# A change to a kernel

A Trainium2 kernel in raw Bass. Each change is traced through the code before it is run; then its result is given, and at the end why.

## The inputs

From the reference program:

~~~python
D_MODEL = 1024
BATCH = 1
SEQ = 512
DEPTH = 1
HEAD_DIM = 64
N_MIXERS = 4
GROUP_WIDTH = D_MODEL // N_MIXERS
N_GROUP_HEADS = GROUP_WIDTH // HEAD_DIM
BLOCK = 128
RMS_EPS = 1e-6
SWA_WINDOW = 128
SWA_KV_HEADS = N_GROUP_HEADS // 2
POOL_WINDOWS = (2, 4, 8, 16)
POOL_GROUP_CH = GROUP_WIDTH // len(POOL_WINDOWS)
CMP_LEN = 32
CMP_STRIDE = 16
SEL_BLOCK = 64
NSA_TOP_N = 16
NSA_WINDOW = 512
NSA_FORCE = 1e4
DN_CONV = 4
DN_CHUNK = 64
N_EXPERT_GROUPS = 4
EXPERTS_PER_GROUP = 4
EXPERT_TOP_K = 2
D_EXPERT = D_MODEL // 2
IN_SIZES = (GROUP_WIDTH, SWA_KV_HEADS * HEAD_DIM, SWA_KV_HEADS * HEAD_DIM,
            GROUP_WIDTH,
            GROUP_WIDTH, 6 * HEAD_DIM, 3 * N_GROUP_HEADS,
            3 * GROUP_WIDTH, GROUP_WIDTH, N_GROUP_HEADS, N_GROUP_HEADS)
IN_WIDTH = sum(IN_SIZES)
IN_OFFSETS = tuple(int(o) for o in np.cumsum(IN_SIZES)[:-1])
kernel_name = 'hybrid_parallel_heads_hier_moe'
F32 = jnp.float32
~~~

The reference program's inputs, by name, type and shape:

~~~text
x: float32 [1, 512, 1024]
c: float32 [1, 1024]
norm_mix: float32 [1, 1024]
norm_ffn: float32 [1, 1024]
final_norm: float32 [1024]
w_ada: float32 [1, 1024, 6144]
b_ada: float32 [1, 6144]
w_in: float32 [1, 1024, 2452]
w_out: float32 [1, 1024, 1024]
attn_sink: float32 [1, 4]
w_pool: float32 [1, 4, 64, 64]
pool_scale: float32 [1, 256]
cmp_pos: float32 [1, 2, 32, 64]
cmp_w1: float32 [1, 2, 2048, 64]
cmp_w2: float32 [1, 2, 64, 64]
conv_w: float32 [1, 4, 768]
a_log: float32 [1, 4]
dt_bias: float32 [1, 4]
dn_norm: float32 [1, 64]
w_route_group: float32 [1, 1024, 4]
b_route_group: float32 [1, 4]
w_route_expert: float32 [1, 1024, 16]
b_route_expert: float32 [1, 16]
w_gate: float32 [1, 4, 4, 1024, 512]
w_up: float32 [1, 4, 4, 1024, 512]
w_down: float32 [1, 4, 4, 512, 1024]
~~~

## The kernel

This version passes the check below. Parts that the changes do not touch are left out, as marked.

~~~python
from contextlib import ExitStack
import concourse.bass as bass
from concourse import mybir
F32 = mybir.dt.float32
BF16 = mybir.dt.bfloat16
I32 = mybir.dt.int32
U32 = mybir.dt.uint32
ALU = mybir.AluOpType
ACT = mybir.ActivationFunctionType
AX = mybir.AxisListType
P = 128
D = 1024
KT = D // P
S = 512
ST = S // P
HD = 64
H = 4
GW = 256
IN_SIZES = dict(aq=256, ak=128, av=128, pool=256, cq=256, ckv=384, cg=12, dqkv=768, dz=256, db=4, da=4)
OFF = {}
_o = 0
for _n, _w in IN_SIZES.items():
    OFF[_n] = _o
    _o += _w
IN_W = _o
CONV = 4
POOLW = (2, 4, 8, 16)
CMP_LEN, CMP_STRIDE = 32, 16
NCMP = (S - CMP_LEN) // CMP_STRIDE + 1
CH = 64
NCH = S // CH
G, EG = 4, 4
E = G * EG
F = 512
FT = F // P
EXTRA = 7
ROWS = (E + EXTRA) * P
EPS = 1e-6
NEG = -1e30
ZBA = 256 + 8
NTOK = ZBA
class Link:
    def __init__(self, eng, done):
        self.eng, self.done, self.n = eng, done, 0
    def __call__(self, ins):
        self.n += 1
        ins.then_inc(self.done, 1)
        self.eng.wait_ge(self.done, self.n)
def sbuf_map(nc):
    base = 16512
    ctx_tensors = {}
    def at(name, off, shape, dt=F32):
        n = 4 if dt in (F32, I32, U32) else 2
        for x in shape[1:]:
            n *= x
        assert base + off + n <= 229368, (name, off, n)
        ctx_tensors[name] = nc.alloc_sbuf_tensor_at(name, shape, dt, offset=base + off)
        spans.append((name, off, n))
        return off + (n + 31) // 32 * 32
    spans = []
    K = 1024
# ... lines 62 to 93 left out
    RX = R1 + 80 * K
# ... lines 95 to 99 left out
    RN = RX + 16 * K
# ... lines 101 to 109 left out
    RH = RN + 16 * K
# ... lines 111 to 179 left out
def build(nc, A, out):
    ctx = ExitStack()
    T = sbuf_map(nc)
# ... lines 183 to 197 left out
    cT, csil = stat("cT", KT), stat("csil", KT)
    mod = stat("mod", 48)
    A1, A2 = stat("A1", KT), stat("A2", KT)
    ss, rstd = stat("ss", ST), stat("rstd", ST)
    ss2, rstd2 = stat("ss2", ST), stat("rstd2", ST)
    sinkb, alogb, dtb = stat("sinkb", H), stat("alogb", H), stat("dtb", H)
# ... lines 204 to 219 left out
    PS = [ctx.enter_context(nc.psum_tensor(f"ps{i}", [P, 512], F32)) for i in range(8)]
    sems = {}
    dve_link, pool_link = [None], [None]
    def sem(name):
        if name not in sems:
            sems[name] = ctx.enter_context(nc.semaphore(name))
        return sems[name]
    W = T["win"]
    CC = (T["cc"], T["cc1"])
    idf, idb, cols = T["idf"], T["idb"], T["cols"]
    def in_cols(name, a=0, n=P):
        return lambda k: W[:, k, OFF[name] + a:OFF[name] + a + n]
    MOVED = {"aq": ((0, 0), (2, 1), (1, 2), (3, 3)), "ckv": ((2, 2), (4, 3), (3, 4), (5, 5))}
# ... lines 233 to 243 left out
    NI = len(items)
    PB = 6
    out_count = []
    seen = {"act": 0, "dve": 0}
    for it in items:
        seen[it[2]] += 1
        out_count.append((it[2], seen[it[2]]))
    ZBA_OUT = 6 + ST - 1
    GSUM = PS[6][:, 64:128]
    def bank_empty(eng, n):
        who, k = out_count[n]
        eng.wait_ge(sem("proj_out_" + who), k)
    def all_out(eng, n):
        for who in ("act", "dve"):
            k = max([c for w, c in out_count[:n + 1] if w == who])
            eng.wait_ge(sem("proj_out_" + who), k)
    def empty_item(eng, scalar, n):
# ... lines 261 to 271 left out
        elif name == "v":
            parts = [(T["va"][:, j, :], bank[:, 0:P]), (T["vsw"][:, j, :], bank[:, P:2 * P]),
                     (T["cg"][:, j, :], bank[:, 2 * P:2 * P + 12])]
        elif name != "ksw":
            dst = T[name][:, j, :]
        if name == "ksw":
            lo, hi = slice(0, HD), slice(HD, P)
            parts = [(T["kselT"][lo, 0, :], bank[lo, :]), (T["kselT"][hi, 0, :], bank[lo, :]),
                     (T["kwinT"][lo, 0, :], bank[hi, :]), (T["kwinT"][hi, 0, :], bank[hi, :])]
        elif name != "v":
            parts = [(dst, src)]
        for n_part, (d, s) in enumerate(parts):
            if scalar:
                ins = nc.scalar.activation(d, s, ACT.Copy, scale=scale)
            elif scale != 1.0:
                ins = nc.vector.tensor_scalar(d, s, scale, None, ALU.mult)
            else:
                ins = nc.vector.tensor_copy(d, s)
        ins.then_inc(signal, 1)
    HP_CHUNKS = 512 // P
    ada_v = A["w_ada"][0].rearrange("(p k) n -> p k n", k=KT)
    win_v = A["w_in"][0].rearrange("(k p) n -> p k n", p=P)
    WIN_GROUPS = [(OFF["dqkv"], OFF["dz"]), (OFF["dz"], IN_W), (OFF["ckv"], OFF["dqkv"]),
                  (OFF["cq"], OFF["ckv"]), (0, OFF["cq"])]
    GROUP_DMAS = (1, 1, 6, 1, 5)
    GROUP_OF = {"cin": 0, "zba": 1, "kcvT": 2, "ksw": 2, "cqT": 3, "aqT": 4, "akT": 4, "plT": 4, "v": 4}
    HPS = 12
    def ada_slot(n):
        if n == 2:
            return T["ada2"][:], sem("ada_in2"), 16
        slot = n if n < 2 else (n + 1) % 2
        return T["ada"][:, slot], sem(f"ada_in{slot}"), 16 * max(1, (n + 1) // 2)
    groups = [("swa", h) for h in range(H)]
    for pair in range(2):
        for kind in ("cmp", "sel", "win"):
            for h in (2 * pair, 2 * pair + 1):
                groups.append((kind, h))
    units = []
    for gi, (kind, h) in enumerate(groups):
        for i in range(ST):
            j0 = max(i - 1, 0) if kind == "swa" else 0
            nk = NCMP if kind == "cmp" else (i + 1 - j0) * P
            units.append((gi, kind, h, i, j0, nk))
    NU = len(units)
    SLOTS = NU // ST
    SCORE, PROB_T, YBANK = PS[5], PS[6], PS[7]
    BANK_DONE = {1: 0, 3: 1, 9: 4, 15: 5}
    def q_of(kind, h, i):
        tok = slice(i * P, (i + 1) * P)
        if kind == "swa":
            pb = HD * (h // 2)
            return T["aqT"][pb:pb + HD, h % 2, tok], pb
        pb = HD * (h % 2)
        return T["cqT"][pb:pb + HD, h // 2, tok], pb
# ... lines 326 to 343 left out
    def act_compress(act):
        act.wait_ge(sem("hid_mm"), 1)
        nc.scalar.activation(T["hid"][:, 0:NCMP], SCORE[:, 0:NCMP], ACT.Silu).then_inc(sem("hid"), 1)
    def dve_compress(dve):
        v = nc.vector
        dve.wait_ge(sem("kc_mm"), 1)
        v.tensor_copy(T["kc"][:, 0:NCMP], SCORE[:, HD:HD + NCMP])
        v.tensor_copy(T["vc"][0:NCMP, :], SCORE[0:NCMP, P:P + HD]).then_inc(sem("kc_out"), 1)
# ... lines 352 to 407 left out
    def dve_attention_start(dve):
        v = nc.vector
        v.tensor_scalar(nsink, sinkb, -1.0, None, ALU.mult).then_inc(sem("cnt"), 1)
        dve.wait_ge(sem("scalars"), 4)
        dve.wait_ge(sem("cnt"), 2)
    def dve_attention_step(dve, s):
        v = nc.vector
        link = dve_link[0]
# ... lines 416 to 448 left out
    def act_attention_step(act, s):
        a = nc.scalar
        if s < NU:
# ... lines 452 to 461 left out
            a.activation(T["pr"][:, s % 2, 0:nk], SCORE[:, 0:nk], ACT.Exp, bias=m,
                         accum_out=den[:, s % 2:s % 2 + 1]).then_inc(sem("exp"), 1)
        if 2 <= s < NU + 2:
            w = s - 2
# ... lines 466 to 477 left out
    def pe_pool_products(pe):
        t = nc.tensor
        pe.wait_ge(sem("pool_d"), 4)
        pe.wait_ge(sem("exp"), NU)
        for c in range(2):
            for b in range(2):
                pb = slice(HD * b, HD * b + HD)
                ins = t.matmul(PS[2 + 2 * c + b][pb, :], T["wpool"][pb, c, :], T["pd"][pb, c, :], start=True, stop=True)
        ins.then_inc(sem("pool_mm"), 1)
    def dve_pool_output(dve):
        v = nc.vector
        dve.wait_ge(sem("pool_mm"), 1)
        for c in range(2):
            for b in range(2):
                pb = slice(HD * b, HD * b + HD)
                v.tensor_scalar(T["yT"][pb, 2 + c, :], PS[2 + 2 * c + b][pb, :], cols[pb, 64 + c:65 + c], None,
                                ALU.mult).then_inc(sem("y_out"), 1)
    def act_dn_norm(act):
        act.wait_ge(sem("var"), 3)
        nc.scalar.activation(rso, sso, ACT.Sqrt).then_inc(sem("sd"), 1)
    def pool_compress(pool):
        g = nc.gpsimd
        all_out(pool, NI - 1)
        x = T["kcvT"][:, 0, :].rearrange("p (n l) -> p n l", l=CMP_STRIDE)
        for b in range(2):
            pos = cols[:, 91 + CMP_STRIDE * b:91 + CMP_STRIDE * (b + 1)]
            ins = g.tensor_tensor(T["kpos"][:, b, :].rearrange("p (n l) -> p n l", l=CMP_STRIDE), x,
                                  pos.unsqueeze(1).broadcast_to([P, S // CMP_STRIDE, CMP_STRIDE]), ALU.add)
        ins.then_inc(sem("kpos"), 1)
    def pool_windows(pool, n):
        g = nc.gpsimd
        link = pool_link[0]
# ... lines 510 to 527 left out
    xn2_d = nc.dram_tensor("xn2_rows", [S, D], F32).ap()
    yo_d = nc.dram_tensor("expert_rows", [ROWS, D], F32).ap()
# ... lines 530 to 532 left out
    NPAIR = E // 2
    def load_gate_up(q, e, b):
        for n, v in enumerate((wg_v, wu_v)):
            q.dma_start(gu[b][:, n], v[e]).then_inc(sem(f"gu_in{b}"), 16)
    def load_down(q, e, b):
        q.dma_start(dn[b][:], wd_v[e]).then_inc(sem(f"dn_in{b}"), 16)
    def sync_moe(sp):
# ... lines 540 to 546 left out
        for i in range(ST):
            if i == 3:
                sp.wait_ge(sem("oproj_mm"), ST)
                load_gate_up(sp, 1, 1)
            sp.wait_ge(sem("xn2"), i + 1)
            sp.dma_start(xn2_d[i * P:(i + 1) * P, :], T["xn2"][:, i % 2, :]).then_inc(sem(f"xn2_st{i % 2}"), 16)
        sp.dma_start(T["fnb"][:], A["final_norm"].partition_broadcast(P)).then_inc(sem("fn_in"), 16)
        with sp.Fori(0, NPAIR - 1) as j:
            for b in range(2):
# ... lines 556 to 565 left out
        for i in range(ST):
            sp.wait_ge(sem("final"), i + 1)
            sp.dma_start(out[0, i * P:(i + 1) * P, :], T["x2"][:, i, :]).then_inc(sem("out_st"), 16)
        sp.wait_ge(sem("out_st"), 16 * ST)
    def pe_rows(pe, n, b, came):
        pe.wait_ge(sem(f"xg_in{b}"), came)
        pe.wait_ge(sem("xgT_a"), n)
        pe.wait_ge(sem("xgT_d"), n)
        for k in range(KT):
            ins = nc.tensor.transpose(PS[6 + k // 4][:, (k % 4) * P:(k % 4 + 1) * P],
                                      T["xg"][:, b, k * P:(k + 1) * P], idf[:])
        ins.then_inc(sem("xg_tr"), 1)
    def pe_gate_up(pe, n, b, came):
        pe.wait_ge(sem(f"gu_in{b}"), came)
        pe.wait_ge(sem("xgT_a"), n + 1)
        pe.wait_ge(sem("xgT_d"), n + 1)
        for k in range(KT):
            for w in range(2):
                ins = nc.tensor.matmul(PS[2 * b + w][:, :], T["xgT"][:, k, :], gu[b][:, w, k, :], start=(k == 0),
                                       stop=(k == KT - 1))
        ins.then_inc(sem("gu_mm"), 1)
    def pe_hidden(pe, n, b):
        pe.wait_ge(sem("hidm"), n + 1)
        for f in range(FT):
            ins = nc.tensor.transpose(PS[2 * b][:, f * P:(f + 1) * P], T["hidm"][:, f * P:(f + 1) * P], idf[:])
        ins.then_inc(sem("hid_tr"), 1)
    def pe_down(pe, n, b, came, first=False):
        pe.wait_ge(sem("hidT"), n + 1)
        pe.wait_ge(sem(f"dn_in{b}"), came)
        if not first:
            pe.wait_ge(sem("yo_d"), n)
        for f in range(FT):
            for w in range(2):
                ins = nc.tensor.matmul(PS[4 + w][:, :], T["hidT"][:, f, :], dn[b][:, f, w * 512:(w + 1) * 512],
                                       start=(f == 0), stop=(f == FT - 1))
        ins.then_inc(sem("dn_mm"), 1)
    def act_rows(act, n):
        act.wait_ge(sem("xg_tr"), n + 1)
        for k in range(4):
            ins = nc.scalar.activation(T["xgT"][:, k, :], PS[6][:, k * P:(k + 1) * P], ACT.Identity,
                                       scale=A2[:, k:k + 1], bias=mod[:, 24 + k:25 + k])
        ins.then_inc(sem("xgT_a"), 1)
    def act_silu(act, n, b):
        act.wait_ge(sem("gu_mm"), n + 1)
        nc.scalar.activation(T["sg"][:], PS[2 * b][:, :], ACT.Silu).then_inc(sem("sg"), 1)
    def act_hidden(act, n, b):
        act.wait_ge(sem("hid_tr"), n + 1)
        nc.scalar.activation(T["hidT"][:].rearrange("p a b -> p (a b)"), PS[2 * b][:, :],
                             ACT.Copy).then_inc(sem("hidT"), 1)
    def act_output(act, n):
        act.wait_ge(sem("yo_d"), n + 1)
        act.dma_start(yo_d.rearrange("(t p) d -> t p d", p=P)[n], T["yo"][:]).then_inc(sem("yo_st"), 16)
    def dve_rows(dve, n):
        dve.wait_ge(sem("xg_tr"), n + 1)
        for k in range(4, KT):
            ins = nc.vector.tensor_scalar(T["xgT"][:, k, :], PS[7][:, (k - 4) * P:(k - 3) * P], A2[:, k:k + 1],
                                          mod[:, 24 + k:25 + k], ALU.mult, ALU.add)
        ins.then_inc(sem("xgT_d"), 1)
    def dve_product(dve, n, b):
        dve.wait_ge(sem("sg"), n + 1)
        nc.vector.tensor_tensor(T["hidm"][:], T["sg"][:], PS[2 * b + 1][:, :], ALU.mult).then_inc(sem("hidm"), 1)
    def dve_output(dve, n, first=False):
        dve.wait_ge(sem("dn_mm"), n + 1)
        if not first:
            dve.wait_ge(sem("yo_st"), n * 16)
        for w in range(2):
            c = slice(w * 512, (w + 1) * 512)
            ins = nc.vector.tensor_tensor(T["yo"][:, c], PS[4 + w][:, :], T["g2b"][:, c], ALU.mult)
        ins.then_inc(sem("yo_d"), 1)
    def extras(eng, body):
        eng.wait_ge(sem("route_i"), 1)
        n_extra = eng.value_load(T["route_i"][0:1, 0:1], min_val=0, max_val=EXTRA)
        for x in range(EXTRA):
            with eng.If(n_extra > x):
                body(x, E + x)
    Y_ORDER = (0, 1, 4, 5, 2, 3, 6, 7)
    def output_products(i, ks):
        for k in ks:
            for n in range(2):
                ins = nc.tensor.matmul(PS[2 * (i % 2) + n][:, :], T["yT"][:, k, i * P:(i + 1) * P],
                                       T["wout"][:, k, n * 512:(n + 1) * 512], start=(k == Y_ORDER[0]),
                                       stop=(k == Y_ORDER[-1]))
        return ins
    def pe_output_start(pe):
        pe.wait_ge(sem("wout_in"), 16)
        pe.wait_ge(sem("wT_out"), ST)
        pe.wait_ge(sem("o_out"), ST)
        pe.wait_ge(sem("y_att"), 4)
        output_products(0, Y_ORDER[:4])
        pe.wait_ge(sem("y_out"), 4)
        output_products(0, Y_ORDER[4:KT - 2])
    def pe_moe(pe):
        t = nc.tensor
        pe.wait_ge(sem("wr_in"), 64)
        pe.wait_ge(sem("y_out"), 6)
        pe.wait_ge(sem("y_att"), 4)
        for k in range(KT):
            t.matmul(PS[7][:, 80:100], mod[:, 24 + k:25 + k].broadcast_to([P, P]), T["wr"][:, k, :], start=(k == 0),
                     stop=(k == KT - 1))
        for i in range(ST + 1):
            if i < ST:
                if i >= 2:
                    pe.wait_ge(sem("x2"), i - 1)
                output_products(i, Y_ORDER if i else Y_ORDER[KT - 2:]).then_inc(sem("oproj_mm"), 1)
            if i >= 1:
                w = i - 1
                pe.wait_ge(sem("xn2"), w + 1)
                if w:
                    pe.wait_ge(sem("x2T"), 2 * w)
                for k in range(KT):
                    ins = t.transpose(PS[4 + k // 4][:, (k % 4) * P:(k % 4 + 1) * P],
                                      T["xn2"][:, w % 2, k * P:(k + 1) * P], idf[:])
                ins.then_inc(sem("x2_tr"), 1)
                pe.wait_ge(sem("x2T"), 2 * w + 2)
                pe.wait_ge(sem("wrA"), 1)
                lg = PS[7][:, w * 20:w * 20 + 20]
                for k in range(KT):
                    ins = t.matmul(lg, T["x2T"][:, k, :], T["wrA"][:, k, :], start=(k == 0), stop=(k == KT - 1))
                ins.then_inc(sem("logit_mm"), 1)
        pe.wait_ge(sem("chosen"), 1)
        ch = T["chosen"]
        rank = PS[6][:, 0:(ST + 1) * E]
        t.matmul(rank, T["before"][:], ch[:].rearrange("p i e -> p (i e)"), start=True, stop=False)
        for i in range(1, ST + 1):
# ... lines 690 to 714 left out
        def extra(x, n):
            pe_rows(pe, n, 0, 16 * (NPAIR + x + 1))
            pe_gate_up(pe, n, 0, 32 * (NPAIR + x + 1))
            pe_hidden(pe, n, 0)
            pe_down(pe, n, 0, 16 * (NPAIR + x + 1))
        extras(pe, extra)
    def pe_rows_first(pe):
        pe.wait_ge(sem("xg_in0"), 16)
        for k in range(KT):
            ins = nc.tensor.transpose(PS[6 + k // 4][:, (k % 4) * P:(k % 4 + 1) * P], T["xg"][:, 0, k * P:(k + 1) * P],
                                      idf[:])
        ins.then_inc(sem("xg_tr"), 1)
    def act_moe(act):
        a = nc.scalar
        for i in range(ST):
            act.wait_ge(sem("x2"), i + 1)
            if i:
                act.wait_ge(sem("ss"), ST + i)
            a.activation(T["sqs"][:], T["x2"][:, i, :], ACT.Square, accum_out=ss2[:, i:i + 1]).then_inc(sem("ss"), 1)
            act.wait_ge(sem("var"), 3 + i + 1)
            a.activation(rstd2[:, i:i + 1], ss2[:, i:i + 1], ACT.Sqrt).then_inc(sem("sd"), 1)
            act.wait_ge(sem("x2_tr"), i + 1)
            if i:
                act.wait_ge(sem("logit_mm"), i)
            for n in range(2):
                a.activation(T["x2T"][:, 4 * n:4 * n + 4, :].rearrange("p a b -> p (a b)"), PS[4 + n][:, :],
                             ACT.Copy).then_inc(sem("x2T"), 1)
        act.wait_ge(sem("exp_in"), 1)
        a.activation(T["eg"][:], T["eg"][:], ACT.Exp).then_inc(sem("exp_out"), 1)
        act.wait_ge(sem("exp_in"), 2)
        a.activation(T["ed"][:], T["ed"][:], ACT.Exp).then_inc(sem("exp_out"), 1)
        load_down(act, 1, 1)
        act_rows(act, 0)
        act_silu(act, 0, 0)
        act_rows(act, 1)
        with act.Fori(0, NPAIR - 1) as j:
            for n, b in ((j * 2 + 1, 1), (j * 2 + 2, 0)):
                act_hidden(act, n - 1, 1 - b)
                act_silu(act, n, b)
                act_rows(act, n + 1)
# ... lines 755 to 762 left out
        def extra(x, n):
            act_rows(act, n)
            act_silu(act, n, 0)
            act_hidden(act, n, 0)
            act_output(act, n)
        extras(act, extra)
        for i in range(ST):
            act.wait_ge(sem("x3"), i + 1)
            if i:
                act.wait_ge(sem("ss"), 2 * ST + i)
            a.activation(T["sqs"][:], T["x2"][:, i, :], ACT.Square, accum_out=ss[:, i:i + 1]).then_inc(sem("ss"), 1)
            act.wait_ge(sem("var"), 3 + ST + i + 1)
            a.activation(rstd[:, i:i + 1], ss[:, i:i + 1], ACT.Sqrt).then_inc(sem("sd"), 1)
    def dve_moe(dve):
        v = nc.vector
        link = dve_link[0]
        dve.wait_ge(sem("wr_in"), 64)
        v.tensor_tensor(T["wrA"][:], T["wr"][:], A2.unsqueeze(2).broadcast_to([P, KT, 20]),
                        ALU.mult).then_inc(sem("wrA"), 1)
        dve.wait_ge(sem("gb"), 4)
        for i in range(ST):
            dve.wait_ge(sem("oproj_mm"), i + 1)
            dve.wait_ge(sem("xr_in"), 16)
            for n in range(2):
                link(v.tensor_tensor(T["x2"][:, i, n * 512:(n + 1) * 512], PS[2 * (i % 2) + n][:, :],
                                     T["g1b"][:, n * 512:(n + 1) * 512], ALU.mult))
            v.tensor_tensor(T["x2"][:, i, :], T["x2"][:, i, :], T["xr"][:, i], ALU.add).then_inc(sem("x2"), 1)
            c = slice(i, i + 1)
            dve.wait_ge(sem("ss"), ST + i + 1)
            v.tensor_scalar(ss2[:, c], ss2[:, c], 1.0 / D, EPS, ALU.mult, ALU.add).then_inc(sem("var"), 1)
            dve.wait_ge(sem("sd"), 3 + i + 1)
            link(v.reciprocal(rstd2[:, c], rstd2[:, c]))
            if i >= 2:
                dve.wait_ge(sem("x2_tr"), i - 1)
                dve.wait_ge(sem(f"xn2_st{i % 2}"), 16)
            v.tensor_scalar(T["xn2"][:, i % 2, :], T["x2"][:, i, :], rstd2[:, c], None, ALU.mult).then_inc(sem("xn2"), 1)
        dve.wait_ge(sem("logit_mm"), ST)
        lg = T["lg"]
        link(v.memset(T["chosen"][:, ST, :], 0.0))
        link(v.tensor_tensor(T["rb"][:], T["rb"][:], PS[7][:, 80:100], ALU.add))
        link(v.tensor_tensor(lg[:], PS[7][:, 0:ST * 20].rearrange("p (i e) -> p i e", i=ST),
                             T["rb"][:].unsqueeze(1).broadcast_to([P, ST, 20]), ALU.add))
        rg, mx, t4, mn, jm = lg[:, :, 0:G], T["mx"][:], T["t4"][:], T["mn"][:], T["jm"][:]
        def wide(x, n=4):
            return x.unsqueeze(2).broadcast_to([P, ST, n])
        def top(src, first):
            link(v.tensor_reduce(mx, src, AX.X, ALU.max))
            link(v.tensor_tensor(t4, src, wide(mx), ALU.is_equal))
            link(v.tensor_tensor(t4, t4, jm.unsqueeze(1).broadcast_to([P, ST, 4]), ALU.mult))
            link(v.tensor_reduce(mn, t4, AX.X, ALU.min))
            link(v.tensor_tensor(first, jm.unsqueeze(1).broadcast_to([P, ST, 4]), wide(mn), ALU.is_equal))
        ohg, oh1, oh2, le, m1 = (T[n][:] for n in ("ohg", "oh1", "oh2", "le", "m1"))
        top(rg, ohg)
        v.tensor_tensor(T["eg"][:], rg, wide(mx), ALU.subtract).then_inc(sem("exp_in"), 1)
        e16 = T["e16"]
        e4 = e16[:].rearrange("p i (g e) -> p i g e", g=G)
        link(v.tensor_tensor(e4, lg[:, :, G:20].rearrange("p i (g e) -> p i g e", g=G),
                             ohg.unsqueeze(3).broadcast_to([P, ST, G, EG]), ALU.mult))
        link(v.tensor_reduce(le, e16[:].rearrange("p i (g e) -> p i e g", g=G), AX.X, ALU.add))
        top(le, oh1)
# ... lines 823 to 893 left out
        def extra(x, n):
            dve_rows(dve, n)
            dve_product(dve, n, 0)
            dve_output(dve, n)
# ... lines 898 to 900 left out
        for i in range(ST + 1):
# ... lines 902 to 910 left out
            c, x = slice(i, i + 1), T["x2"][:, i, :]
            dve.wait_ge(sem("ss"), 2 * ST + i + 1)
            v.tensor_scalar(ss[:, c], ss[:, c], 1.0 / D, EPS, ALU.mult, ALU.add).then_inc(sem("var"), 1)
            dve.wait_ge(sem("sd"), 3 + ST + i + 1)
            link(v.reciprocal(rstd[:, c], rstd[:, c]))
            v.scalar_tensor_tensor(x, x, rstd[:, c], T["fnb"][:], ALU.mult, ALU.mult).then_inc(sem("final"), 1)
# ... lines 917 to 922 left out
        def gather(n):
            g.indirect_dma_start(T["xg"][:, n % 2 if n < E else 0, :], None, xn2_d,
                                 at(ap=T["list"][:, n:n + 1], axis=0)).then_inc(
                sem(f"xg_in{n % 2 if n < E else 0}"), 16)
# ... lines 927 to 930 left out
        def extra(x, n):
            pool.wait_ge(sem("xg_tr"), n)
            gather(n)
            pool.wait_ge(sem("yo_st"), 16 * (n + 1))
# ... lines 935 to 941 left out
    def _(sp):
        def load_ada(n):
            if n >= 3:
                sp.wait_ge(sem("ada_used"), {3: 1, 4: 2}.get(n, n - 1))
            to, signal, _ = ada_slot(n)
            sp.dma_start(to, ada_v[:, :, n * 512:(n + 1) * 512]).then_inc(signal, 16)
        sp.dma_start(cT, A["c"][0].rearrange("(p k) -> p k", k=KT)).then_inc(sem("c_in"), 16)
        sp.dma_start(T["x"][:], A["x"][0].rearrange("(i p) d -> p i d", p=P)).then_inc(sem("x_in"), 16)
        for n in range(4):
            load_ada(n)
        for g, (a, b) in enumerate(WIN_GROUPS):
            moved = {0: "aq", OFF["ckv"]: "ckv"}.get(a)
            if moved:
                for f, to in MOVED[moved]:
                    f, to = a + HD * f, a + HD * to
                    sp.dma_start(W[:, :, to:to + HD], win_v[:, :, f:f + HD]).then_inc(sem(f"win_in{g}"), 16)
                if moved == "ckv":
                    sp.dma_start(W[:, :, a:a + P], win_v[:, :, a:a + P]).then_inc(sem(f"win_in{g}"), 16)
                a += IN_SIZES[moved]
            sp.dma_start(W[:, :, a:b], win_v[:, :, a:b]).then_inc(sem(f"win_in{g}"), 16)
        sp.wait_ge(sem("xT"), KT)
        for name, o in (("g1b", 2 * D), ("g2b", 5 * D)):
            sp.dma_start(T[name][:], A["b_ada"][0, o:o + D].partition_broadcast(P)).then_inc(sem("gb_in"), 16)
        for n in range(4, HPS):
            load_ada(n)
        sp.wait_ge(sem("proj_mm"), NI)
        w1v = A["cmp_w1"][0].rearrange("b (l d) e -> b d l e", d=HD)
        sp.dma_start(T["w1"][0:HD], w1v[0]).then_inc(sem("w1_in"), 16)
        sp.dma_start(T["w1"][HD:P], w1v[1]).then_inc(sem("w1_in"), 16)
        sp.dma_start(T["w2"][0:HD], A["cmp_w2"][0, 0]).then_inc(sem("w1_in"), 16)
        sp.dma_start(T["w2"][HD:P], A["cmp_w2"][0, 1]).then_inc(sem("w1_in"), 16)
        sp.wait_ge(sem("kc_out"), 1)
        sp.dma_start(T["wout"][:], A["w_out"][0].rearrange("(k p) n -> p k n", p=P)).then_inc(sem("wout_in"), 16)
        sync_moe(sp)
    @block.gpsimd
    def _(pool):
        link = pool_link[0] = Link(pool, sem("pool_step"))
        g = nc.gpsimd
        def select(t, pattern, base, cm, fill, op=ALU.is_ge):
            link(g.affine_select(out=t, in_=t, pattern=pattern, compare_op=op, fill=fill, base=base,
                                 channel_multiplier=cm))
        for t in (idf[:], idb[:]):
            link(g.memset(t, 0.0))
            select(t, [[-1, P]], 0, 1, 1.0, ALU.not_equal)
# ... lines 986 to 1027 left out
            g.tensor_scalar(T["hT"][:, k, :], T["hT"][:, k, :], A1[:, k:k + 1], mod[:, k:k + 1],
                            ALU.mult, ALU.add).then_inc(sem("hT_pool"), 1)
        link(g.memset(T["zero"][:], 0.0))
        for x in range(EXTRA):
            r = (E + x) * P
            g.dma_start(yo_d[r:r + P, :].rearrange("p (a b) -> p a b", b=P),
                        T["zero"][:].unsqueeze(1).broadcast_to([P, D // P, P])).then_inc(sem("yo_zero"), 16)
        pool.wait_ge(sem("dtok_out"), 6)
        for n in range(2):
# ... lines 1037 to 1040 left out
        def sl_decays(i):
            if i >= 1:
                pool.wait_ge(sem("dec_mm"), i)
            g.tensor_tensor(T["asl"][:], T["sl"][:].unsqueeze(1).broadcast_to([P, H, P]),
                            ga[:, i, :].unsqueeze(2).broadcast_to([P, H, P]), ALU.mult).then_inc(sem("asl"), 1)
        for i in range(ST):
            def scaled(dst, src, col):
                o = T[dst][:, i, :].rearrange("p (h d) -> p h d", h=H)
                x = T["dtok"][:, i, src * GW:(src + 1) * GW].rearrange("p (h d) -> p h d", h=H)
                return g.tensor_tensor(o, x, col.unsqueeze(2).broadcast_to([P, H, HD]), ALU.mult)
# ... lines 1051 to 1059 left out
            for lv in range(1, 6):
                pool.wait_ge(sem("low"), i + 1)
                if lv >= 3:
                    pool.wait_ge(sem("y_mm"), 5 * i + lv - 2)
                elif i >= 1:
                    pool.wait_ge(sem("y_mm"), 5 * i)
                g.tensor_tensor(CC[lv % 2][:], T["low"][:], T["lev"][:, lv].unsqueeze(1).broadcast_to([P, H, P]),
                                ALU.mult).then_inc(sem("cc"), 1)
            pool_windows(pool, i)
        pool_moe(pool)
    @block.scalar
    def _(act):
        link = Link(act, sem("act_step"))
        a = nc.scalar
        rows = T["small"]
        q = sem("small_in")
        act.dma_start(T["small"][0:48, :], A["b_ada"][0].rearrange("(r c) -> r c", c=P)).then_inc(q, 16)
        act.dma_start(T["small"][48:56, :], A["norm_mix"][0].rearrange("(r c) -> r c", c=P)).then_inc(q, 16)
        act.dma_start(T["small"][56:64, :], A["norm_ffn"][0].rearrange("(r c) -> r c", c=P)).then_inc(q, 16)
        act.dma_start(T["small"][64:66, :], A["pool_scale"][0].rearrange("(r c) -> r c", c=P)).then_inc(q, 16)
        act.dma_start(T["small"][66:90, :], A["conv_w"][0].rearrange("j (r c) -> (j r) c", c=P)).then_inc(q, 16)
        for b in range(2):
            act.dma_start(T["small"][90:91, HD * b:HD * b + HD], A["dn_norm"]).then_inc(q, 16)
            act.dma_start(T["small"][91:123, HD * b:HD * b + HD], A["cmp_pos"][0, b]).then_inc(q, 16)
        for n, (t, name) in enumerate(((sinkb, "attn_sink"), (alogb, "a_log"), (dtb, "dt_bias"))):
            act.dma_start(t, A[name][0].partition_broadcast(P)).then_inc(sem("bc_in"), 16)
        for b in range(2):
            act.dma_start(T["wpool"][HD * b:HD * b + HD],
                          A["w_pool"][0].rearrange("(c b) i o -> b i c o", b=2)[b]).then_inc(sem("bc_in"), 16)
        act.dma_start(T["wr"][:, :, 0:G], A["w_route_group"][0].rearrange("(k p) e -> p k e", p=P)).then_inc(sem("wr_in"), 16)
        act.dma_start(T["wr"][:, :, G:20], A["w_route_expert"][0].rearrange("(k p) e -> p k e", p=P)).then_inc(sem("wr_in"), 16)
        act.dma_start(T["rb"][:, 0:G], A["b_route_group"][0].partition_broadcast(P)).then_inc(sem("wr_in"), 16)
        act.dma_start(T["rb"][:, G:20], A["b_route_expert"][0].partition_broadcast(P)).then_inc(sem("wr_in"), 16)
        act.wait_ge(sem("c_in"), 16)
        a.activation(csil, cT, ACT.Silu).then_inc(sem("csil"), 1)
        for i in range(ST):
            act.wait_ge(sem("x_in"), 16)
            if i:
                act.wait_ge(sem("ss"), i)
            a.activation(T["hT"][:, 0:2, :].rearrange("p a b -> p (a b)"), T["x"][:, i, :], ACT.Square,
                         accum_out=ss[:, i:i + 1]).then_inc(sem("ss"), 1)
        act.wait_ge(sem("var"), 1)
        a.activation(rstd, ss, ACT.Sqrt).then_inc(sem("sd"), 1)
        for k in range(KT):
            act.wait_ge(sem("xT"), k + 1)
            a.activation(T["hT"][:, k, :], PS[k % 4][:, :], ACT.Copy).then_inc(sem("xT_out"), 1)
        def silu_conv(c):
            act.wait_ge(sem("conv_done"), c + 1)
            a.activation(T["cout"][:, c % 2, :], T["cout"][:, c % 2, :], ACT.Silu).then_inc(sem("conv_silu"), 1)
        for n in range(NI):
            if items[n][2] == "act":
                act.wait_ge(sem("proj_mm"), n + 1)
                empty_item(act, True, n)
            if 2 <= n < 8:
                silu_conv(n - 2)
            if n == ZBA_OUT:
                all_out(act, ZBA_OUT)
                act.wait_ge(sem("bc_in"), 80)
                zb = T["zba"]
                a.activation(beta, zb[:, :, GW:GW + H], ACT.Sigmoid).then_inc(sem("scalars"), 1)
                a.activation(zb[:, :, 0:GW], zb[:, :, 0:GW], ACT.Silu).then_inc(sem("scalars"), 1)
                a.activation(negA, alogb, ACT.Exp).then_inc(sem("scalars"), 1)
            if n == ZBA_OUT + 1:
                act.wait_ge(sem("sp_abs"), 1)
# ... lines 1124 to 1126 left out
            if n == ZBA_OUT + 4:
                act.wait_ge(sem("sq_sum"), 2)
                act.wait_ge(sem("var"), 2)
                a.activation(rqk, sqk, ACT.Sqrt).then_inc(sem("sd"), 1)
                act.wait_ge(sem("g_mm"), 1)
                a.activation(egc.rearrange("p a b -> p (a b)"), GSUM[:, 0:16], ACT.Exp)
# ... lines 1133 to 1172 left out
    GB = {4: ("g1b", 0), 5: ("g1b", 1), 10: ("g2b", 0), 11: ("g2b", 1)}
    @block.vector
    def _(dve):
        v = nc.vector
        link = dve_link[0] = Link(dve, sem("dve_step"))
        def ada_sum(n):
            o = T[f"acc{n % 2}"][:]
            piece, signal, came = ada_slot(n)
            dve.wait_ge(signal, came)
            if n >= 2:
                dve.wait_ge(sem("ada_mm"), n - 1)
            link(v.tensor_scalar(o, piece[:, 0, :], csil[:, 0:1], None, ALU.mult))
            for k in range(1, KT):
                ins = v.scalar_tensor_tensor(o, piece[:, k, :], csil[:, k:k + 1], o, ALU.mult, ALU.add)
                if k < KT - 1:
                    link(ins)
            ins.then_inc(sem("ada_used"), 1)
        dve.wait_ge(sem("csil"), 1)
        ada_sum(0)
        dve.wait_ge(sem("ss"), ST)
        v.tensor_scalar(ss, ss, 1.0 / D, EPS, ALU.mult, ALU.add).then_inc(sem("var"), 1)
        dve.wait_ge(sem("sd"), 1)
        link(v.reciprocal(rstd, rstd))
        for i in range(ST):
# ... lines 1197 to 1209 left out
            v.tensor_scalar(T["hT"][:, k, :], T["hT"][:, k, :], A1[:, k:k + 1], mod[:, k:k + 1],
                            ALU.mult, ALU.add).then_inc(sem("hT_dve"), 1)
        for b in range(2):
            dve.wait_ge(sem("xT"), KT)
            v.memset(T["cin"][:, b, 0:CONV], 0.0).then_inc(sem("cin_pad"), 1)
        dve.wait_ge(sem("masks"), 2)
        v.reciprocal(poolrec, poolrec).then_inc(sem("cnt"), 1)
# ... lines 1217 to 1229 left out
        def log_decays_in():
            all_out(dve, ZBA_OUT)
            dve.wait_ge(sem("bc_in"), 80)
            za = T["zba"][:, :, GW + H:GW + 2 * H]
            link(v.tensor_tensor(sp1, za, dtb.unsqueeze(1).broadcast_to([P, ST, H]), ALU.add))
            v.scalar_tensor_tensor(sp2, sp1, -1.0, sp1, ALU.mult, ALU.min).then_inc(sem("sp_abs"), 1)
        def log_decays():
            dve.wait_ge(sem("sp_ln"), 1)
            link(v.scalar_tensor_tensor(sp1, sp1, 0.0, sp2, ALU.max, ALU.add))
            dve.wait_ge(sem("scalars"), 3)
            v.scalar_tensor_tensor(ga, sp1, -1.0, negA.unsqueeze(1).broadcast_to([P, ST, H]), ALU.mult,
                                   ALU.mult).then_inc(sem("ga"), 1)
        def square_sums():
            dve.wait_ge(sem("qk_sq"), 2)
            for n in range(2):
                v.tensor_reduce(sqk[:, :, 4 * n:4 * n + 4], T["sq"][:, n].rearrange("p i (h d) -> p i h d", h=H),
                                AX.X, ALU.add).then_inc(sem("sq_sum"), 1)
            dve.wait_ge(sem("sq_sum"), 2)
            v.tensor_scalar(sqk, sqk, 1e-6, None, ALU.add).then_inc(sem("var"), 1)
        rq, rk = rqk[:, :, 0:4], rqk[:, :, 4:8]
        def token_scales():
            dve.wait_ge(sem("sd"), 2)
            link(v.reciprocal(rqk, rqk))
            link(v.tensor_scalar(rq, rq, 0.125, None, ALU.mult))
            dve.wait_ge(sem("g_exp"), 1)
            dve.wait_ge(sem("scalars"), 1)
            link(v.tensor_tensor(rqe, rq, egc, ALU.mult))
            link(v.tensor_tensor(rkd, rk, kdec, ALU.mult))
            link(v.tensor_tensor(rkbe, rk, egc, ALU.mult))
            v.tensor_tensor(rkbe, rkbe, beta, ALU.mult).then_inc(sem("d_scales"), 1)
# ... lines 1260 to 1296 left out
        def flat(t):
            return t[:].rearrange("p a b -> p (a b)")
        def output_squares(i):
            dve.wait_ge(sem("o_out"), i + 1)
            o = T["osb"][:, i, :]
            link(v.tensor_tensor(T["qd"][:, i, :], o, o, ALU.mult))
            link(v.tensor_reduce(sso[:, i, :], T["qd"][:, i, :].rearrange("p (h d) -> p h d", h=H), AX.X, ALU.add))
            link(v.tensor_tensor(o, o, T["zba"][:, i, 0:GW], ALU.mult))
        for i in range(ST):
# ... lines 1306 to 1320 left out
            link(v.scalar_tensor_tensor(tt[:], low[:], -1.0, T["lev"][:, 0].unsqueeze(1).broadcast_to([P, H, P]),
                                        ALU.mult, ALU.mult))
            v.tensor_tensor(tt[:], tt[:], idf[:].unsqueeze(1).broadcast_to([P, H, P]), ALU.add).then_inc(sem("tt"), 1)
            dve.wait_ge(sem("kk_mm"), 2 * i + 2)
            v.tensor_tensor(flat(T["dec"]), PS[3][:, :], flat(T["dec"]), ALU.mult).then_inc(sem("intra"), 1)
# ... lines 1326 to 1359 left out
        output_squares(ST - 1)
        v.tensor_scalar(sso, sso, 1.0 / HD, EPS, ALU.mult, ALU.add).then_inc(sem("var"), 1)
        dve_pool_output(dve)
        dve.wait_ge(sem("sd"), 3)
        link(v.reciprocal(rso, rso))
        for i in range(ST):
            o = T["osb"][:, i, :].rearrange("p (h d) -> p h d", h=H)
            v.tensor_tensor(o, o, rso[:, i, :].unsqueeze(2).broadcast_to([P, H, HD]), ALU.mult).then_inc(sem("o_tok"), 1)
        for c in range(2):
            dve.wait_ge(sem("o_tr"), c + 1)
# ... lines 1370 to 1372 left out
    def _(pe):
        t = nc.tensor
        pe.wait_ge(sem("ident"), 2)
        for k in range(KT):
# ... lines 1377 to 1379 left out
            for i in range(ST):
                ins = t.transpose(PS[k % 4][:, i * P:(i + 1) * P], T["xn"][:, i, k * P:(k + 1) * P], idf[:])
            ins.then_inc(sem("xT"), 1)
        pe.wait_ge(sem("small_in"), 16 * 9)
        t.transpose(PS[7][:, 0:123], T["small"][0:123, :], idf[0:123, 0:123]).then_inc(sem("small_tr"), 1)
        def ada(hp):
            pe.wait_ge(sem("ada_used"), hp + 1)
            acc = T[f"acc{hp % 2}"][:]
            if hp in GB:
                if hp > 4:
                    pe.wait_ge(sem("gb"), {5: 1, 10: 2, 11: 3}[hp])
                ins = t.matmul(PS[7][:, :], T["ones"][:], acc, start=True, stop=True)
            else:
                for c in range(HP_CHUNKS):
                    ins = t.matmul(PS[6][:, 4 * hp + c:4 * hp + c + 1], acc[:, c * P:(c + 1) * P],
                                   T["ones"][:, 0:1], start=True, stop=True)
            ins.then_inc(sem("ada_mm"), 1)
        for hp in range(4):
            ada(hp)
        for n, (name, j, _) in enumerate(items):
            pe.wait_ge(sem(f"win_in{GROUP_OF[name]}"), 16 * GROUP_DMAS[GROUP_OF[name]])
            if n == 0:
                pe.wait_ge(sem("hT_dve"), KT // 2)
                pe.wait_ge(sem("hT_pool"), KT // 2)
            if n >= PB:
                bank_empty(pe, n - PB)
            bank = PS[n % PB]
            if name in ("zba", "v"):
                tok = slice(j * P, (j + 1) * P)
                if name == "zba":
                    cuts = [(bank[:, 0:ZBA], lambda k: W[:, k, OFF["dz"]:OFF["dz"] + ZBA])]
                else:
                    cuts = [(bank[:, 0:P], in_cols("av")), (bank[:, P:2 * P], in_cols("ckv", 4 * HD)),
                            (bank[:, 2 * P:2 * P + 12], in_cols("cg", 0, 12))]
                for o, w in cuts:
                    for k in range(KT):
                        ins = t.matmul(o, T["hT"][:, k, tok], w(k), start=(k == 0), stop=(k == KT - 1))
            else:
                w = {"cin": in_cols("dqkv", P * j), "kcvT": in_cols("ckv"), "ksw": in_cols("ckv", 2 * HD),
                     "cqT": in_cols("cq", P * j), "aqT": in_cols("aq", P * j), "akT": in_cols("ak"),
                     "plT": in_cols("pool", P * j)}[name]
                for k in range(KT):
                    ins = t.matmul(bank[:, :], w(k), T["hT"][:, k, :], start=(k == 0), stop=(k == KT - 1))
# ... lines 1423 to 1556 left out
_NAMES = ["x", "c", "norm_mix", "norm_ffn", "final_norm", "w_ada", "b_ada", "w_in", "w_out", "attn_sink", "w_pool",
          "pool_scale", "cmp_pos", "cmp_w1", "cmp_w2", "conv_w", "a_log", "dt_bias", "dn_norm", "w_route_group",
          "b_route_group", "w_route_expert", "b_route_expert", "w_gate", "w_up", "w_down"]
def kernel(**inputs):
# ... lines 1561 to 1565 left out
    for name in _NAMES:
        a = np.ascontiguousarray(inputs[name])
        arrays["in_" + name] = a
        views[name] = nc.dram_tensor("in_" + name, a.shape, mybir.dt.from_np(a.dtype), kind="ExternalInput").ap()
    out = nc.dram_tensor("out_y", (1, S, D), F32, kind="ExternalOutput").ap()
# ... lines 1571 to 1574 left out
~~~

## The check

Each version is built for the chip and then run in the instruction-level simulator with its race detector on. The run must end, and the outputs must be finite and agree with the reference within bounds. A version can fail by a data race, a semaphore race, a deadlock, NaN or inf, wrong values, a read of memory that it has not written, or a refusal by the build. The simulator fills memory that was never written with NaN and refuses most reads of bytes that still belong to an earlier tile.

## Change 1, to the kernel above

~~~diff
--- before.py
+++ after.py
@@ -293,7 +293,7 @@
     win_v = A["w_in"][0].rearrange("(k p) n -> p k n", p=P)
     WIN_GROUPS = [(OFF["dqkv"], OFF["dz"]), (OFF["dz"], IN_W), (OFF["ckv"], OFF["dqkv"]),
                   (OFF["cq"], OFF["ckv"]), (0, OFF["cq"])]
-    GROUP_DMAS = (1, 1, 6, 1, 5)
+    GROUP_DMAS = (3, 1, 6, 1, 5)
     GROUP_OF = {"cin": 0, "zba": 1, "kcvT": 2, "ksw": 2, "cqT": 3, "aqT": 4, "akT": 4, "plT": 4, "v": 4}
     HPS = 12
     def ada_slot(n):
@@ -669,12 +669,12 @@
                 output_products(i, Y_ORDER if i else Y_ORDER[KT - 2:]).then_inc(sem("oproj_mm"), 1)
             if i >= 1:
                 w = i - 1
-                pe.wait_ge(sem("xn2"), w + 1)
+                pe.wait_ge(sem("x2"), w + 1)
                 if w:
                     pe.wait_ge(sem("x2T"), 2 * w)
                 for k in range(KT):
                     ins = t.transpose(PS[4 + k // 4][:, (k % 4) * P:(k % 4 + 1) * P],
-                                      T["xn2"][:, w % 2, k * P:(k + 1) * P], idf[:])
+                                      T["x2"][:, w, k * P:(k + 1) * P], idf[:])
                 ins.then_inc(sem("x2_tr"), 1)
                 pe.wait_ge(sem("x2T"), 2 * w + 2)
                 pe.wait_ge(sem("wrA"), 1)
@@ -731,14 +731,14 @@
             if i:
                 act.wait_ge(sem("ss"), ST + i)
             a.activation(T["sqs"][:], T["x2"][:, i, :], ACT.Square, accum_out=ss2[:, i:i + 1]).then_inc(sem("ss"), 1)
-            act.wait_ge(sem("var"), 3 + i + 1)
-            a.activation(rstd2[:, i:i + 1], ss2[:, i:i + 1], ACT.Sqrt).then_inc(sem("sd"), 1)
             act.wait_ge(sem("x2_tr"), i + 1)
             if i:
                 act.wait_ge(sem("logit_mm"), i)
             for n in range(2):
                 a.activation(T["x2T"][:, 4 * n:4 * n + 4, :].rearrange("p a b -> p (a b)"), PS[4 + n][:, :],
                              ACT.Copy).then_inc(sem("x2T"), 1)
+            act.wait_ge(sem("var"), 3 + i + 1)
+            a.activation(rstd2[:, i:i + 1], ss2[:, i:i + 1], ACT.Sqrt).then_inc(sem("sd"), 1)
         act.wait_ge(sem("exp_in"), 1)
         a.activation(T["eg"][:], T["eg"][:], ACT.Exp).then_inc(sem("exp_out"), 1)
         act.wait_ge(sem("exp_in"), 2)
@@ -793,15 +793,16 @@
             dve.wait_ge(sem("sd"), 3 + i + 1)
             link(v.reciprocal(rstd2[:, c], rstd2[:, c]))
             if i >= 2:
-                dve.wait_ge(sem("x2_tr"), i - 1)
                 dve.wait_ge(sem(f"xn2_st{i % 2}"), 16)
             v.tensor_scalar(T["xn2"][:, i % 2, :], T["x2"][:, i, :], rstd2[:, c], None, ALU.mult).then_inc(sem("xn2"), 1)
         dve.wait_ge(sem("logit_mm"), ST)
         lg = T["lg"]
         link(v.memset(T["chosen"][:, ST, :], 0.0))
         link(v.tensor_tensor(T["rb"][:], T["rb"][:], PS[7][:, 80:100], ALU.add))
-        link(v.tensor_tensor(lg[:], PS[7][:, 0:ST * 20].rearrange("p (i e) -> p i e", i=ST),
-                             T["rb"][:].unsqueeze(1).broadcast_to([P, ST, 20]), ALU.add))
+        for i in range(ST):
+            ins = v.scalar_tensor_tensor(lg[:, i, :], PS[7][:, i * 20:(i + 1) * 20], rstd2[:, i:i + 1], T["rb"][:],
+                                         ALU.mult, ALU.add)
+        link(ins)
         rg, mx, t4, mn, jm = lg[:, :, 0:G], T["mx"][:], T["t4"][:], T["mn"][:], T["jm"][:]
         def wide(x, n=4):
             return x.unsqueeze(2).broadcast_to([P, ST, n])
@@ -958,6 +959,10 @@
                 if moved == "ckv":
                     sp.dma_start(W[:, :, a:a + P], win_v[:, :, a:a + P]).then_inc(sem(f"win_in{g}"), 16)
                 a += IN_SIZES[moved]
+            if g == 0:
+                for a in range(a, b - 2 * P, 2 * P):
+                    sp.dma_start(W[:, :, a:a + 2 * P], win_v[:, :, a:a + 2 * P]).then_inc(sem("win_in0"), 16)
+                a += 2 * P
             sp.dma_start(W[:, :, a:b], win_v[:, :, a:b]).then_inc(sem(f"win_in{g}"), 16)
         sp.wait_ge(sem("xT"), KT)
         for name, o in (("g1b", 2 * D), ("g2b", 5 * D)):
@@ -1071,7 +1076,8 @@
     def _(act):
         link = Link(act, sem("act_step"))
         a = nc.scalar
-        rows = T["small"]
+        act.wait_ge(sem("c_in"), 16)
+        a.activation(csil, cT, ACT.Silu).then_inc(sem("csil"), 1)
         q = sem("small_in")
         act.dma_start(T["small"][0:48, :], A["b_ada"][0].rearrange("(r c) -> r c", c=P)).then_inc(q, 16)
         act.dma_start(T["small"][48:56, :], A["norm_mix"][0].rearrange("(r c) -> r c", c=P)).then_inc(q, 16)
@@ -1081,6 +1087,12 @@
         for b in range(2):
             act.dma_start(T["small"][90:91, HD * b:HD * b + HD], A["dn_norm"]).then_inc(q, 16)
             act.dma_start(T["small"][91:123, HD * b:HD * b + HD], A["cmp_pos"][0, b]).then_inc(q, 16)
+        for i in range(ST):
+            act.wait_ge(sem("x_in"), 16)
+            if i:
+                act.wait_ge(sem("ss"), i)
+            a.activation(T["hT"][:, 0:2, :].rearrange("p a b -> p (a b)"), T["x"][:, i, :], ACT.Square,
+                         accum_out=ss[:, i:i + 1]).then_inc(sem("ss"), 1)
         for n, (t, name) in enumerate(((sinkb, "attn_sink"), (alogb, "a_log"), (dtb, "dt_bias"))):
             act.dma_start(t, A[name][0].partition_broadcast(P)).then_inc(sem("bc_in"), 16)
         for b in range(2):
@@ -1090,14 +1102,6 @@
         act.dma_start(T["wr"][:, :, G:20], A["w_route_expert"][0].rearrange("(k p) e -> p k e", p=P)).then_inc(sem("wr_in"), 16)
         act.dma_start(T["rb"][:, 0:G], A["b_route_group"][0].partition_broadcast(P)).then_inc(sem("wr_in"), 16)
         act.dma_start(T["rb"][:, G:20], A["b_route_expert"][0].partition_broadcast(P)).then_inc(sem("wr_in"), 16)
-        act.wait_ge(sem("c_in"), 16)
-        a.activation(csil, cT, ACT.Silu).then_inc(sem("csil"), 1)
-        for i in range(ST):
-            act.wait_ge(sem("x_in"), 16)
-            if i:
-                act.wait_ge(sem("ss"), i)
-            a.activation(T["hT"][:, 0:2, :].rearrange("p a b -> p (a b)"), T["x"][:, i, :], ACT.Square,
-                         accum_out=ss[:, i:i + 1]).then_inc(sem("ss"), 1)
         act.wait_ge(sem("var"), 1)
         a.activation(rstd, ss, ACT.Sqrt).then_inc(sem("sd"), 1)
         for k in range(KT):
@@ -1397,7 +1401,8 @@
         for hp in range(4):
             ada(hp)
         for n, (name, j, _) in enumerate(items):
-            pe.wait_ge(sem(f"win_in{GROUP_OF[name]}"), 16 * GROUP_DMAS[GROUP_OF[name]])
+            group = GROUP_OF[name]
+            pe.wait_ge(sem(f"win_in{group}"), 16 * (GROUP_DMAS[group] if group else j // 2 + 1))
             if n == 0:
                 pe.wait_ge(sem("hT_dve"), KT // 2)
                 pe.wait_ge(sem("hT_pool"), KT // 2)
~~~

### Trace

1. The hunks, in the order of the diff.
   - (a) `GROUP_DMAS` entry 0 becomes 3; it concerns `win_in0`.
   - (b) `pe_moe`: the transposes read `T["x2"][:, w, ...]` and wait on `x2`, no longer on `xn2`; banks PS[4] and PS[5].
   - (c) `act_moe`: the `var` wait and the Sqrt into `rstd2` move behind the `x2T` copies.
   - (d) `dve_moe`: the `x2_tr` wait goes; the logits become four `scalar_tensor_tensor` on PS[7], `rstd2`, `rb`.
   - (e) sync queue: group 0 of `w_in` is split into 256-column DMAs on `win_in0`.
   - (f) scalar queue: `rows` goes; the Silu of `cT` and the four Squares move earlier.
   - (g) PE: the item wait becomes `16 * (GROUP_DMAS[group] if group else j // 2 + 1)`.

2. Hunk (e), the loop. For g = 0, a = OFF["dqkv"] and b = a + 768. `range(a, b - 2 * P, 2 * P)` gives a and a + 256. After the loop a is a + 256, and `a += 2 * P` gives a + 512. The closing DMA carries [a + 512, a + 768). That makes three DMAs of 256 columns, with no gap and no overlap, and matches the count 3 in (a). `moved` is None here, because a is neither 0 nor OFF["ckv"]. The shapes are W[128, 8, 256] on both sides.

3. Hunk (g). The item "cin" j reads columns `OFF["dqkv"] + P * j`. The waits run: j = 0, 1 at 16; j = 2, 3 at 32; j = 4, 5 at 48. Chunk j // 2 does hold the needed columns: j = 2 reads 256 to 383, in the second DMA. Groups 1 to 4 keep their totals, 16, 96, 16, 80.

4. What does a value of 16 on `win_in0` prove? The sync queue issues the three DMAs one after the other:
   `sp.dma_start(W[:, :, a:a + 2 * P], ...).then_inc(sem("win_in0"), 16)` twice, then the closing one with `sem(f"win_in{g}")`. There is no wait between them on sp, so all three can be in flight. Each increments the same semaphore by 16.
   The Trainium skill's page on DMA states that a DMA's 16 increments come from up to 16 engines that finish independently, and that two DMAs in flight sharing one semaphore let a wait pass before the earlier one has fully landed, since the later one's early completions fill the count. With 128 partitions each DMA runs on 16 engines. Eight engines that have finished both the first and the second chunk give 16, while the other eight still owe the first chunk.
   So the wait at 16 for j = 0 can be met by increments of the first, second or third DMA. The wait at 32 has the same flaw. Only 48, the total, is unambiguous. FIFO issue on the queue does not repair this, as the same page says completion is not FIFO per issuing engine.

5. Does something else on PE cover the first chunk? At n = 0 PE also waits on `hT_dve` and `hT_pool`, and earlier on `xT` and `ada_used`. Those follow the `x` load and the `ada` loads, which use other semaphores. None of them waits on `win_in0`. No printed line orders the first chunk's landing before `t.matmul(bank[:, :], w(k), T["hT"][:, k, :], ...)`. The suspicion stands.

6. Do the other shared DMA semaphores show the same form? `small_in` is awaited at 16 * 9, `wr_in` at 64 and `bc_in` at 80, each the total of the DMAs printed. `xn2_st{i % 2}` is awaited at 16 before the second store on that parity can be issued, because sp waits `xn2` i + 1. `ada_in{slot}` is reloaded only after `ada_used`. The partial wait of (g) is thus new.

7. Hunk (b). `x2` is incremented by the add that finishes T["x2"][:, i, :], so `wait_ge(sem("x2"), w + 1)` covers the read at w = 0 through 3. The printed later write of x2 is the final normalisation, after all `logit_mm`; the lines between are partly left out. PS[4] and PS[5] are guarded by `x2T` at 2 * w. The x2 rows are fp32 like xn2 and `idf`, so the operands are legal.

8. Hunks (b) and (c), a cycle? For i = 0 the DVE increments `x2`, waits `ss`, increments `var`, and waits `sd`. ACT increments `ss`, then waits `x2_tr` 1. PE does output_products(0), then in its trip 1 output_products(1), which needs no x2 wait, then `x2` 1, and the transposes. ACT copies, then waits `var` 4, already given, and raises `sd` to 4.
   At i = 2 PE waits `x2` 1 and then `x2` 2, both given by DVE before its own `sd` wait. ACT waits `logit_mm` i, which PE gives once `x2T` reaches 2i. At i = 3 PE trip 4 has no products. No cycle appears.

9. Hunk (d). The removed `x2_tr` wait guarded xn2's slot against PE's reads; PE reads xn2 no longer, and the store is still covered by `xn2_st`. The formula is x2·wrA scaled by rstd2 per row plus rb, which equals the earlier logits. Each op has one PSUM tensor, one [P, 1] scalar and one SBUF tensor, which is allowed. `rstd2` and `rb` were written through `link`. The four outputs are disjoint and the last is linked; the DVE is strict FIFO.

10. Hunk (f). `c_in` and `x_in` are first on the sync queue and depend on nothing from ACT, so the earlier waits cannot block. `ss` counts are unchanged. Whether an unprinted line of this block still uses `rows` cannot be seen; the verdict does not lean on it.

11. Weighing. Steps 7 to 10 leave no fault in the routing part. Steps 4 and 5 leave one: the waits at 16 and 32 on `win_in0` can be satisfied by different DMAs' increments. It lies in the structure of the program, at the first projection item, before everything else. The same lapse would leave W read unordered, but it is met as a semaphore race. The forecast is a failure by semaphore race.

Verdict before the run: it fails with a semaphore race (chance of passing: 6 in 100).

### Result

The version failed with a semaphore race.

~~~text
SemaphoreRace: PE (I-3424) waits for semaphore $106 win_in0 >= 16, which can be met by SP (I-203) (incremented it to 16) and also by SP (I-205) (incremented it to 48): on hardware the wait may pass after either.
~~~

## Trying a fix

Step 4 found it: I-203, an earlier chunk DMA, lifts `win_in0` to 16, while I-205, the closing one, can also meet PE's wait, I-3424. Each chunk needs its own semaphore. Waiting for 48 throughout would close it too, but would lose the chunked start.

~~~diff
--- before.py
+++ after.py
@@ -294,5 +294,5 @@
     WIN_GROUPS = [(OFF["dqkv"], OFF["dz"]), (OFF["dz"], IN_W), (OFF["ckv"], OFF["dqkv"]),
                   (OFF["cq"], OFF["ckv"]), (0, OFF["cq"])]
-    GROUP_DMAS = (3, 1, 6, 1, 5)
+    GROUP_DMAS = (1, 1, 6, 1, 5)
     GROUP_OF = {"cin": 0, "zba": 1, "kcvT": 2, "ksw": 2, "cqT": 3, "aqT": 4, "akT": 4, "plT": 4, "v": 4}
     HPS = 12
@@ -962,5 +962,6 @@
             if g == 0:
                 for a in range(a, b - 2 * P, 2 * P):
-                    sp.dma_start(W[:, :, a:a + 2 * P], win_v[:, :, a:a + 2 * P]).then_inc(sem("win_in0"), 16)
+                    chunk = (a - OFF["dqkv"]) // (2 * P)
+                    sp.dma_start(W[:, :, a:a + 2 * P], win_v[:, :, a:a + 2 * P]).then_inc(sem(f"cin_in{chunk}"), 16)
                 a += 2 * P
             sp.dma_start(W[:, :, a:b], win_v[:, :, a:b]).then_inc(sem(f"win_in{g}"), 16)
@@ -1403,5 +1404,6 @@
         for n, (name, j, _) in enumerate(items):
             group = GROUP_OF[name]
-            pe.wait_ge(sem(f"win_in{group}"), 16 * (GROUP_DMAS[group] if group else j // 2 + 1))
+            signal = f"cin_in{j // 2}" if name == "cin" and j < 4 else f"win_in{group}"
+            pe.wait_ge(sem(signal), 16 * GROUP_DMAS[group])
             if n == 0:
                 pe.wait_ge(sem("hT_dve"), KT // 2)
~~~

`cin_in0`, `cin_in1` and `win_in0` each receive one DMA's 16, so every wait names the chunk that its two items read. The totals of groups 1 to 4 stay. Two more semaphores should fit, though the full count is not printed. The remaining risk is a fault in the routing or scalar-queue hunks that this race hid, or a left-out user of `win_in0`; steps 7 to 10 make the first unlikely. Chance of passing: 85 in 100.

The patched version passed the check.

The run confirms that the semaphore race is gone and that no other fault stopped the check; the patched version was not run on a chip. The patch cures the fault: the three loads and their early start stay, each wait of a `cin` item asks for the full 16 of the one DMA on its semaphore, and the only cost is two more semaphores. No printed place shows the same slip. The other hunks passed together and were not tested one by one.

## Why change 1 failed

The deciding rule is the Trainium skill's on DMA: a DMA's 16 increments come from engines that finish independently, and completion is not FIFO per issuing engine, so a later DMA's engines can fill an earlier one's count. Before the change one DMA carried the whole `dqkv` group, so 16 was the full total. On a chip the first matmuls could read W before it lands, so harm is real, though not run.

The trace in hindsight. Step 4 decided it, and its example holds: eight engines done with two chunks give 8 × 2 = 16. Steps 2 and 3 recount correctly, as do the totals in step 6: nine, four and five DMAs for 144, 64 and 80. One detail of step 5 is not borne out by the printed lines: they show PE incrementing `xT` after its transposes, not waiting on it. The conclusion of that step does not rest on this. Step 11 places the fault before everything else, but the printed PE lines run the transposes and `ada(0)` to `ada(3)` before the first projection item; the forecast does not rest on that either. Step 10 left a doubt about a later use of `rows`, and step 7 rested partly on left-out lines. The patched version keeps those hunks as they were and passes, so both doubts are settled for the check.

To carry over. When one load is split into several DMAs so that consumers can start early, look at each wait on that semaphore for an increment that it does not count. Such an increment is safe when it is ordered after the wait, or after the increments that the wait counts. When it is ordered after neither, the count does not identify which DMA landed.
